# A change to a kernel

A Trainium2 kernel in Tile. Each change is traced through the code before it is run; then its result is given, and at the end why.

## The inputs

From the reference program:

~~~python
D_MODEL = 1024
BATCH = 1
SEQ = 512
DEPTH = 1
DEC_BATCH = 8
DEC_SEQ = 8
PAST_LEN = 1024
PAGE_SIZE = 128
GLA_HEADS = 4
GLA_DK = 64
GLA_DV = 128
GLA_QK = GLA_HEADS * GLA_DK
GLA_V = GLA_HEADS * GLA_DV
GLA_GATE_RANK = 16
GLA_GATE_NORM = 16.0
GLA_CHUNK = 64
DIL_HEADS = 8
DIL_HD = 64
DIL_W = DIL_HEADS * DIL_HD
DIL_PATTERNS = ((128, 1), (512, 4), (2048, 16))
DIL_WMAX = 2048
Q_BLOCK = 128
D_MIX = GLA_V + DIL_W
SPLIT_POINTS = (GLA_QK, 2 * GLA_QK, 2 * GLA_QK + GLA_V, 2 * GLA_QK + GLA_V + GLA_GATE_RANK,
                2 * GLA_QK + 2 * GLA_V + GLA_GATE_RANK, 2 * GLA_QK + 2 * GLA_V + GLA_GATE_RANK + DIL_W,
                2 * GLA_QK + 2 * GLA_V + GLA_GATE_RANK + 2 * DIL_W)
D_IN = 2 * GLA_QK + 2 * GLA_V + GLA_GATE_RANK + 3 * DIL_W
N_MEM = 256
MEM_HEADS = 4
MEM_HD = D_MODEL // MEM_HEADS
N_GROUPS = 4
EXP_PER_GROUP = 8
N_EXPERTS = N_GROUPS * EXP_PER_GROUP
TOP_K = 2
D_EXPERT = 512
MOE_BLOCK = 128
EPS = 1e-6
~~~

The reference program's inputs, by name, type and shape:

~~~text
x_prompt: float32 [1, 512, 1024]
x_sample: float32 [8, 8, 1024]
cache_swa_k: float32 [1, 8, 1024, 8, 64]
cache_swa_v: float32 [1, 8, 1024, 8, 64]
state_gla: float32 [1, 8, 4, 64, 128]
cache_mem_k: float32 [1, 8, 256, 4, 256]
cache_mem_v: float32 [1, 8, 256, 4, 256]
mem_prompt: float32 [1, 256, 1024]
g_norm1: float32 [1, 1024]
w_in: float32 [1, 1024, 3088]
w_gk2: float32 [1, 16, 256]
b_gk: float32 [1, 256]
g_gla_out: float32 [1, 128]
w_out: float32 [1, 1024, 1024]
g_norm2: float32 [1, 1024]
g_mem: float32 [1, 1024]
w_cq: float32 [1, 1024, 1024]
w_mk: float32 [1, 1024, 1024]
w_mv: float32 [1, 1024, 1024]
w_co: float32 [1, 1024, 1024]
g_norm3: float32 [1, 1024]
w_gr: float32 [1, 1024, 4]
b_gr: float32 [1, 4]
w_er: float32 [1, 1024, 32]
b_er: float32 [1, 32]
w_e1: float32 [1, 32, 1024, 512]
w_e3: float32 [1, 32, 1024, 512]
w_e2: float32 [1, 32, 512, 1024]
g_final: float32 [1024]
~~~

## The kernel

This version passes the check below. Parts that the changes do not touch are left out, as marked.

~~~python
import math
from contextlib import ExitStack
import numpy as np
import concourse.bass as bass
import concourse.tile as tile
from concourse import mybir
from concourse._compat import with_exitstack
F32 = mybir.dt.float32
F32R = mybir.dt.float32r
BF16 = mybir.dt.bfloat16
U8 = mybir.dt.uint8
I32 = mybir.dt.int32
AF = mybir.ActivationFunctionType
OP = mybir.AluOpType
AX = mybir.AxisListType
PSUM = bass.MemoryType.PSUM
T = 576
NP_ = 512
D = 1024
KT = 8
NEG = -1.0e30
# ... lines 22 to 25 left out
KEEP = [j for j in range(512) if j % 16 < 8] + list(range(512, 1024))
def _ln_count(d):
# ... lines 28 to 31 left out
    return np.where(c > 0, np.log(np.maximum(c, 1)), NEG)
def _constants():
    p = np.arange(128)
    c = {}
    same = (p[:, None] // 64) == (p[None] // 64)
    tri_p = (same & (p[:, None] <= p[None])) / 16.0
# ... lines 38 to 44 stand in the diff
    c["cst"] = np.concatenate([np.eye(128), tri_p, tri_s, strict, np.ones((128, 128)), iota, i32, rowmask8, bb2, bb4],
                              axis=1).astype(np.float32)
    masks = []
    j, i = p[:, None], p[None]
    for s in LEVELS:
        m = (j // (2 * s) == i // (2 * s)) & (j % (2 * s) < s)
        masks.append(m[:, p % (2 * s) >= s])
# ... lines 52 to 58 left out
    ds = 1024 + t[:, None] - np.asarray(KEEP)[None]
# ... lines 60 to 67 left out
C_ID, C_TP, C_TS, C_ST, C_ON, C_IO, C_I32, C_RM8, C_BB2, C_BB4, C_END = np.cumsum(
    [0, 128, 128, 128, 128, 128, 128, 32, 8, 2, 4]).tolist()
def _lay_out(inputs):
    f = {k: np.asarray(v) for k, v in inputs.items()}
    ca = np.ascontiguousarray
# ... lines 73 to 76 left out
    def stat(w):
        n = w.shape[1] // 128
        return ca(w.reshape(KT, 128, n, 128).transpose(2, 1, 0, 3))
    def mov(w):
        n = w.shape[1] // 256
        return ca(w.reshape(2, 4, 128, n, 256).transpose(3, 0, 2, 1, 4))
    a["xT"] = feat(x)
# ... lines 84 to 92 stand in the diff
    a["w_cq"] = stat(f["w_cq"][0])
    a["w_co"] = stat(f["w_co"][0])
    a["w_mk"] = stat(f["w_mk"][0])
    a["w_mv"] = mov(f["w_mv"][0])
# ... lines 97 to 104 stand in the diff
    a["kc"] = ca(k.transpose(0, 3, 2, 1))
    v = f["cache_swa_v"][0][:, KEEP].reshape(8, 6, 128, 512)
    a["vc"] = ca(v.transpose(0, 2, 1, 3))
    s = f["state_gla"][0].reshape(8, 2, 2, 64, 128)
    a["s0"] = ca(s.transpose(2, 3, 1, 0, 4).reshape(128, 2, 8, 128))
    mk = f["cache_mem_k"][0].reshape(2, 4, 256, 4, 2, 128)
    a["mkc"] = ca(mk.transpose(3, 0, 5, 1, 4, 2))
    mv = f["cache_mem_v"][0].reshape(2, 4, 2, 128, 4, 256)
# ... lines 113 to 120 stand in the diff
    "mv": (256, D), "gss": (128, 2, 8, 128),
}
def _gather(o):
    y = np.asarray(o["y"])
    kb = np.asarray(o["kbT"]).transpose(2, 1, 0).reshape(T, 8, 64)
    vb = np.asarray(o["vb"]).reshape(T, 8, 64)
    mk = np.asarray(o["mkT"]).transpose(2, 1, 0).reshape(1, 1, 256, 4, 256)
    gss = np.asarray(o["gss"]).reshape(2, 64, 2, 8, 128).transpose(3, 2, 0, 1, 4).reshape(1, 8, 4, 64, 128)
    return tuple(np.ascontiguousarray(v) for v in (
        y[:512].reshape(1, 512, D), y[512:].reshape(8, 8, D), kb[:512].reshape(1, 1, 512, 8, 64),
        vb[:512].reshape(1, 1, 512, 8, 64), np.asarray(o["gsp"]).reshape(1, 1, 4, 64, 128), mk,
        np.asarray(o["mv"]).reshape(1, 1, 256, 4, 256), kb[512:].reshape(1, 8, 8, 8, 64),
        vb[512:].reshape(1, 8, 8, 8, 64), gss))
@with_exitstack
def body(ctx: ExitStack, tc: tile.TileContext, I, O, dbg=None):
    nc = tc.nc
    pe, ve, ac, gp, sy = nc.tensor, nc.vector, nc.scalar, nc.gpsimd, nc.sync
    def pool(stack, name, bufs=1, side=None, **kw):
        if side is not None:
            kw["side"] = side
        return stack.enter_context(tc.tile_pool(name=name, bufs=bufs, **kw))
    ac.preload_act_table_set("natural_log_exp_and_others")
    const = pool(ctx, "const")
# ... lines 144 to 150 stand in the diff
    ones = cst[:, C_ON:C_ON + 128]
    def rsqrt(out, in_, n):
        ac.activation(out, in_, AF.Ln, bias=eps[0:out.shape[0], 0:1], scale=1.0 / n)
        ac.activation(out, out, AF.Exp, scale=-0.5)
# ... lines 155 to 158 left out
    def one():
        return sm.tile([128, 512], F32, name="sm")
    def pjt():
        return pj.tile([128, 512], F32, name="pj")
# ... lines 163 to 182 stand in the diff
            ve.tensor_tensor(lo, x, hi.bitcast(F32), op=OP.subtract)
        else:
            ac.activation(hi, x, AF.Copy, scale=g)
            ve.scalar_tensor_tensor(lo, x, g, hi.bitcast(F32), op0=OP.mult, op1=OP.subtract)
    def sumsq(acc, x, k, tmp_pool, bufs=2):
        if k == 0:
            ac.activation(acc, x, AF.Square)
        else:
            s = tmp_pool.tile([128, acc.shape[1]], F32, name="sqt", bufs=bufs)
            ac.activation(s, x, AF.Square)
            ve.tensor_tensor(acc, acc, s, op=OP.add)
    def norm_cols(acc, n, R, new):
        for c0 in range(0, n, 288):
            c1 = min(n, c0 + 288)
            p = new()[:, 0:c1 - c0]
            pe.matmul(p, lhsT=ones, rhs=acc[:, c0:c1], start=True, stop=True)
            rsqrt(R[:, c0:c1], p, D)
    def norm_rows(acc, n, R, new):
        nt = -(-n // 128)
        p = new()
        for i in range(nt):
            m = min(128, n - i * 128)
            pe.matmul(p[0:m, i:i + 1], lhsT=acc[:, i * 128:i * 128 + m], rhs=ones[:, 0:1], start=True, stop=True,
                      skip_group_check=True)
# ... lines 207 to 263 stand in the diff
    kbT = kvb.tile([128, 4, T], F32, name="kbT")
    vb = kvb.tile([128, 5, 512], F32, name="vb")
    oap = pool(kst, "oap")
    oaT = oap.tile([128, 4, T], F32, name="oaT")
    gst = ExitStack()
# ... lines 269 to 301 stand in the diff
            pe.matmul(p, lhsT=lrT[:, i * 128:i * 128 + m], rhs=wgk, start=True, stop=True)
            u = gl.tile([128, 256], F32, name="gu", bufs=2)[0:m]
            ac.activation(u, p, AF.Abs)
            ac.activation(u, u, AF.Exp, scale=-1.0)
            ac.activation(u, u, AF.Ln, bias=ones[0:m, 0:1])
            ve.scalar_tensor_tensor(la[0:m, i], p, 0.0, u, op0=OP.min, op1=OP.subtract)
# ... lines 308 to 325 left out
    rows = [slice(hh * 64, hh * 64 + 64) for hh in range(2)]
# ... lines 327 to 335 left out
        ve.tensor_tensor(kp, kp, k, op=OP.mult)
# ... lines 337 to 339 left out
        ve.tensor_tensor(qe, eb, q, op=OP.mult)
# ... lines 341 to 348 left out
        ds = [one(), one()]
# ... lines 350 to 393 left out
        for i0, i1, m in ((0, 4, 128), (4, 5, 64)):
# ... lines 395 to 441 left out
    def gla_norm(hp, src, m, i0, nt):
        for hh in range(2):
            x = src[hh][0:m, 0:nt * 128].rearrange("p (i c) -> p i c", c=128)
            o = gl.tile([128, 4, 128], F32, name="onrm", bufs=2)[0:m, 0:nt]
            ss = gl.tile([128, 4], F32, name="oss", bufs=2)[0:m, 0:nt]
            ac.activation(o, x, AF.Square)
            ve.tensor_reduce(ss, o, axis=AX.X, op=OP.add)
# ... lines 449 to 463 stand in the diff
        if n < 4:
            return lambda c, p: ve.scalar_tensor_tensor(qbT[:, n, c], p, 0.125, R1[:, c], op0=OP.mult, op1=OP.mult)
        return lambda c, p: ve.tensor_tensor(kbT[:, n - 4, c], p, R1[:, c], op=OP.mult)
    for n in (0, 4, 1, 5, 2, 6, 3, 7):
        proj_stat(wsplit(I["w_qkb"][n]), xhi, xlo, T, ev_qkb(n))
    gp.dma_start(O["kbT"], kbT)
    def ev_vb(cc, i, m, p):
# ... lines 471 to 491 left out
        L = (i + 1) * 128
# ... lines 493 to 498 left out
        ac.activation(P, P, AF.Exp, bias=mx[:, 1:2], accum_out=mx[:, 2:3])
        ve.reciprocal(mx[:, 3:4], mx[:, 2:3])
        ve.tensor_scalar(P, P, mx[:, 3:4], None, op0=OP.mult)
        tp = dps_("t", 1)[:, :L]
# ... lines 503 to 565 left out
        ac.activation(P, P, AF.Exp, bias=mx[:, 3:4], accum_out=mx[:, 4:5])
# ... lines 567 to 569 left out
        tp = dps_("q", 2)
# ... lines 571 to 573 left out
        tp = dps_("q", 2)
# ... lines 575 to 580 left out
    def dil_sample_values(pr, pT, mx):
# ... lines 582 to 598 left out
        ve.scalar_tensor_tensor(oc, ov[:, 128:256], mx[:, 7:8], oc, op0=OP.mult, op1=OP.add)
        tp = dps_("q", 2)
        pe.transpose(tp[:, 0:128], oc, ident)
        for hh in range(2):
            r = rows[hh]
            ve.tensor_copy(obT[r, :, 512 + pr * 16:528 + pr * 16].rearrange("p h (b t) -> p h b t", b=2),
                           tp[r, 0:128].rearrange("p (h b two t) -> p h b two t", h=4, b=2, two=2)[:, :, :, hh])
# ... lines 606 to 612 stand in the diff
        w = dil_sample_weights(i)
        dil_prompt(i, None if i else values)
        dil_sample_values(i, *w)
    mparts = [hilo.tile([128, KT, 256], F32R, name=n) for n in ("hi0", "lo0")]
    mhi, mlo = ([t[:, k] for k in range(KT)] for t in mparts)
    with ExitStack() as st:
        mp = pool(st, "memT", side="right")
        Rm = mp.tile([128, 256], F32, name="Rm")
        Rmt = mp.tile([128, 2], F32, name="Rmt")
# ... lines 622 to 628 stand in the diff
        norm_rows(acc, 256, Rmt, pjt)
        for n in range(8):
            proj_stat(wsplit(I["w_mk"][n]), mhi, mlo, 256,
# ... lines 632 to 638 stand in the diff
    for k in range(KT):
        split_tile(oaT[:, k] if k < 4 else obT[:, k - 4], mixhi[k], mixlo[k])
    if dbg:
        sy.dma_start(dbg["obT"], obT)
# ... lines 643 to 646 left out
    hT = hpool.tile([128, KT, T], F32, name="hT")
# ... lines 648 to 651 left out
    R2 = rpool.tile([128, T], F32, name="R1")
    acc2 = cp.tile([128, T], F32, name="acc")
# ... lines 654 to 718 left out
        tp = one()
# ... lines 720 to 734 left out
        tp = one()
# ... lines 736 to 756 left out
    acc_t = keep.tile([128, 5, D], F32, name="acc_t")
    nhi = keep.tile([128, 5, D], F32R, name="nhi")
    nlo = keep.tile([128, 5, D], F32R, name="nlo")
    posm = keep.tile([128, 5, 32], F32, name="posm")
    rgp = keep.tile([128, 5, 32, 4], F32R, name="rgp")
    cnt = keep.tile([128, 32], F32, name="cnt")
    wpa = pool(ctx, "experts_a", side="right")
    gp.memset(nhi[64:128, 4].bitcast(F32), 0.0)
# ... lines 765 to 836 stand in the diff
        ve.scalar_tensor_tensor(w1, e2, 1.0, sg_, op0=OP.add, op1=OP.mult)
# ... lines 838 to 845 stand in the diff
        ve.tensor_tensor(oh2, oh2, w2.to_broadcast(b32), op=OP.mult)
        ve.tensor_tensor(gm[:, :, :, 1], gm[:, :, :, 1], oh2, op=OP.add)
# ... lines 848 to 873 stand in the diff
    mw = pool(ws, "moe")
    xps = pool(ws, "xps", bufs=3, space=PSUM)
    hps = pool(ws, "hps", bufs=2, space=PSUM)
    cps = pool(ws, "cps", bufs=3, space=PSUM)
    iota = cst[:, C_IO:C_IO + 128]
    def xp_():
        return xps.tile([128, 512], F32, name="xp")
    def hp_():
        return hps.tile([128, 512], F32, name="hp")
    chunk = [0]
    def wchunk(src, n=2048):
        i = chunk[0] % (CHUNK_A + CHUNK_B)
        chunk[0] += 1
        w = (wpa if i < CHUNK_A else wpb).tile([128, 2048], F32, name=f"wc{i}")[:, 0:n]
        sy.dma_start(w, src)
        return w
    def dispatch(q):
        oh = mw.tile([128, 5, 256], F32R, name="oh", bufs=2)
        for e in range(0, 4, 2):
# ... lines 893 to 901 stand in the diff
        ps = xp_()
        for i in range(5):
            pe.matmul(ps[:, 0:8], lhsT=oh[:, i], rhs=rgp[:, i, 2 * p:2 * p + 2].rearrange("p e c -> p (e c)"),
                      start=(i == 0), stop=(i == 4))
        for e in range(2):
# ... lines 907 to 915 stand in the diff
                for i in range(5):
                    for s, src in enumerate((nhi, nlo)):
                        pe.matmul(ps[:, k * n:k * n + n], lhsT=src[:, i, kk * 128:kk * 128 + 128], rhs=oh[:, i],
                                  start=(k == 0 and i == 0 and s == 0), stop=(k == g - 1 and i == 4 and s == 1),
                                  skip_group_check=True)
            y = X[:, b * g:b * g + g]
            ps = ps.rearrange("p (a b) -> p a b", b=n)
            if b % 2:
                ac.activation(y, ps, AF.Copy)
            else:
                ve.tensor_copy(y, ps)
    def onehot_t(oh):
        oT = mw.tile([128, T], F32R, name="oT", bufs=2)
        for i0, i1 in ((0, 4), (4, 5)):
            ps = xp_()
            for i in range(i0, i1):
                m = 128 if i < 4 else 64
                pe.transpose(ps[:, (i - i0) * 128:(i - i0) * 128 + m], oh[0:m, i].bitcast(F32), ident[0:m, 0:m])
# ... lines 934 to 1040 stand in the diff
    arrays = _lay_out(inputs)
    nc = bacc.Bacc("TRN2", target_bir_lowering=False, num_devices=1)
    I = {n: nc.dram_tensor(n, a.shape, mybir.dt.from_np(a.dtype), kind="ExternalInput").ap() for n, a in arrays.items()}
    O = {n: nc.dram_tensor("o_" + n, s, F32, kind="ExternalOutput").ap() for n, s in OUTS.items()}
    with tile.TileContext(nc) as tc:
        body(tc, I, O)
    r = run_bass_kernel_spmd(nc, [arrays], core_ids=[0])
    return _gather({n: r.results[0]["o_" + n] for n in OUTS})
~~~

## The check

Each version is built for the chip and then run in the instruction-level simulator with its race detector on. The run must end, and the outputs must be finite and agree with the reference within bounds. A version can fail by a data race, a semaphore race, a deadlock, NaN or inf, wrong values, a read of memory that it has not written, or a refusal by the build. The simulator fills memory that was never written with NaN and refuses most reads of bytes that still belong to an earlier tile. Tile gives a tile its slot at its first write; tiles of one tag take their slots in the order in which the code first writes them, while other ready work may be reordered; a deadlock over slots is found when the kernel is built.

## Change 1, to the kernel above

~~~diff
--- before.py
+++ after.py
@@ -38,7 +38,7 @@
     tri_s = (((p[:, None] // 8) == (p[None] // 8)) & (p[:, None] <= p[None])) / 16.0
     strict = (p[:, None] < p[None]) * 1.0
     iota = np.broadcast_to(np.arange(128) + 1.0, (128, 128))
-    i32 = np.broadcast_to(np.arange(32) * 1.0, (128, 32))
+    i32 = np.broadcast_to(32.0 - np.arange(32), (128, 32))
     rowmask8 = (p[:, None] // 8 == np.arange(8)[None]) * 1.0
     bb2 = ((p[:, None] // 16) % 2 == np.arange(2)[None]) * 1.0
     bb4 = ((p[:, None] // 8) % 4 == np.arange(4)[None]) * 1.0
@@ -84,9 +84,10 @@
     a["memT"] = feat(f["mem_prompt"][0])
     w = f["w_in"][0]
     a["w_qka"] = stat(w[:, 0:512])
-    a["w_lr"] = ca(w[:, 1024:1040].reshape(KT, 128, 16).transpose(1, 0, 2))
-    a["w_va"] = mov(w[:, 512:1024])
-    a["w_ra"] = mov(w[:, 1040:1552])
+    va_lr = np.concatenate([w[:, 512:768], w[:, 1024:1040]], 1)
+    a["w_va0"] = ca(va_lr.reshape(2, 4, 128, 272).transpose(0, 2, 1, 3))
+    a["w_va1"] = mov(w[:, 768:1024])[0]
+    a["w_ra"] = stat(w[:, 1040:1552])
     a["w_qkb"] = stat(w[:, 1552:2576])
     a["w_vb"] = mov(w[:, 2576:3088])
     a["w_o"] = stat(f["w_out"][0])
@@ -97,8 +98,9 @@
     a["w_gk"] = np.concatenate([f["w_gk2"][0], f["b_gk"]], 0)
     cols = [f[n][0].reshape(KT, 128).T for n in ("g_norm1", "g_norm2", "g_norm3", "g_mem")]
     a["gcol"] = ca(np.stack(cols, 1))
-    a["g_gla"] = f["g_gla_out"]
+    a["g_gla"] = f["g_gla_out"].reshape(128, 1)
     a["g_fin"] = f["g_final"].reshape(1, D)
+    a["g_n3"] = f["g_norm3"]
     a["w_r"] = ca(np.concatenate([f["w_gr"][0], f["w_er"][0]], 1).reshape(KT, 128, 36).transpose(1, 0, 2))
     a["b_r"] = np.concatenate([f["b_gr"], f["b_er"]], 1)
     k = f["cache_swa_k"][0][:, KEEP].reshape(8, 768, 4, 128)
@@ -113,8 +115,8 @@
     a["mvc"] = ca(mv.transpose(4, 0, 3, 1, 2, 5))
     w13 = np.concatenate([f["w_e1"][0], f["w_e3"][0]], 2).reshape(32, 4, 2, 128, 1024)
     a["w13"] = ca(w13.transpose(0, 1, 3, 2, 4)).reshape(32, 4, 128, 2048)
-    w2 = f["w_e2"][0].reshape(32, 2, 2, 128, D)
-    a["w2"] = ca(w2.transpose(0, 1, 3, 2, 4)).reshape(32, 2, 128, 2048)
+    w2 = f["w_e2"][0].reshape(32, 4, 128, 2, 512)
+    a["w2"] = ca(w2.transpose(0, 3, 2, 1, 4)).reshape(32, 2, 128, 2048)
     return a
 OUTS = {
     "y": (T, D), "kbT": (128, 4, T), "vb": (T, 512), "gsp": (2, 128, 128), "mkT": (128, 8, 256),
@@ -144,7 +146,6 @@
     gcol = const.tile([128, 4, 8], F32, name="gcol")
     sy.dma_start(gcol, I["gcol"])
     cst = const.tile([128, C_END], F32, name="cst")
-    lmask = const.tile([128, 512], U8, name="lmask")
     eps = const.tile([128, 1], F32, name="eps")
     ve.memset(eps, EPS)
     ident = cst[:, C_ID:C_ID + 128]
@@ -163,20 +164,26 @@
     hilo = pool(ps1, "hilo")
     wpool = pool(ps1, "wpool")
     rpool = pool(ps1, "rpool")
+    lmask = rpool.tile([128, 512], U8, name="lmask")
     def acts():
         out = []
         for part in ("hi", "lo"):
             t = [hilo.tile([128, 4, T], F32R, name=f"{part}{i}") for i in range(2)]
             out.append([t[k // 4][:, k % 4] for k in range(KT)])
         return out
-    def wsplit(src, shape=(128, 8, 128)):
+    def wload(src, shape=(128, 8, 128)):
         w = wpool.tile(list(shape), F32, name="wst", bufs=2)
         sy.dma_start(w.rearrange("p a b -> p (a b)"), src.rearrange("p a b -> p (a b)"))
-        hi = wpool.tile(list(shape), F32R, name="whi", bufs=3)
-        lo = wpool.tile(list(shape), F32R, name="wlo", bufs=3)
+        return w
+    def wparts(w):
+        shape = w.shape
+        hi = wpool.tile(list(shape), F32R, name="whi", bufs=2)
+        lo = wpool.tile(list(shape), F32R, name="wlo", bufs=2)
         ac.activation(hi, w, AF.Copy)
         ve.tensor_tensor(lo, w, hi.bitcast(F32), op=OP.subtract)
         return hi, lo
+    def wsplit(src, shape=(128, 8, 128)):
+        return wparts(wload(src, shape))
     def split_tile(x, hi, lo, g=None):
         if g is None:
             ac.activation(hi, x, AF.Copy)
@@ -207,57 +214,65 @@
         for a, b, m in ((0, n // 128, 128), (n // 128, nt, n % 128)):
             if b > a:
                 rsqrt(R[0:m, a:b], p[0:m, a:b], D)
-    def proj_stat(w, xhi, xlo, n, evac, M=128, order=tuple(range(KT))):
+    def proj_stat(w, xhi, xlo, n, evac, new=None):
         whi, wlo = w
-        for c0 in range(0, n, 288):
-            c1 = min(n, c0 + 288)
-            p = pjt()[0:M, 0:c1 - c0]
-            for ki, k in enumerate(order):
+        cols = [slice(c0, min(n, c0 + 288)) for c0 in range(0, n, 288)]
+        for group in [cols] if new else [[c] for c in cols]:
+            ps = [(new or pjt)()[:, 0:c.stop - c.start] for c in group]
+            for k in range(KT):
                 for s, (a, b) in enumerate(((whi, xhi), (whi, xlo), (wlo, xhi))):
-                    pe.matmul(p, lhsT=a[:, k, :M], rhs=b[k][:, c0:c1], start=(ki == 0 and s == 0),
-                              stop=(ki == KT - 1 and s == 2))
-            evac(slice(c0, c1), p)
-    def proj_mov(src, xhi, xlo, n, evac):
+                    for c, p in zip(group, ps):
+                        pe.matmul(p, lhsT=a[:, k], rhs=b[k][:, c], start=(k == 0 and s == 0), stop=(k == KT - 1 and s == 2))
+            if evac is None:
+                return list(zip(group, ps))
+            for c, p in zip(group, ps):
+                evac(c, p)
+    def proj_mov(blocks, xhi, xlo, n, evac):
         nt = -(-n // 128)
-        for cc in range(src.shape[0]):
-            outs = [pjt() for _ in range(0, nt, 2)]
+        for cc, src in enumerate(blocks):
+            w = src.shape[-1]
+            if w > 256:
+                outs = [one()[:, 0:w] for _ in range(nt)]
+            else:
+                outs = [o[:, c:c + w] for o in [pjt() for _ in range(0, nt, 2)] for c in (0, 256)]
             for kh in range(2):
-                whi, wlo = wsplit(src[cc, kh], (128, 4, 256))
+                whi, wlo = wsplit(src[kh], (128, 4, w))
                 for i in range(nt):
                     m = min(128, n - i * 128)
-                    o = outs[i // 2][0:m, (i % 2) * 256:(i % 2) * 256 + 256]
+                    head, tail = (True, True) if w > 256 else (i % 2 == 0, i % 2 == 1 or i == nt - 1)
                     for k in range(4):
                         xk = kh * 4 + k
                         for s, (a, b) in enumerate(((xhi, whi), (xhi, wlo), (xlo, whi))):
-                            pe.matmul(o, lhsT=a[xk][:, i * 128:i * 128 + m], rhs=b[:, k, :],
-                                      start=(kh == 0 and k == 0 and s == 0 and i % 2 == 0),
-                                      stop=(kh == 1 and k == 3 and s == 2 and (i % 2 == 1 or i == nt - 1)),
-                                      skip_group_check=True)
+                            pe.matmul(outs[i][0:m], lhsT=a[xk][:, i * 128:i * 128 + m], rhs=b[:, k, :],
+                                      start=(kh == 0 and k == 0 and s == 0 and head),
+                                      stop=(kh == 1 and k == 3 and s == 2 and tail), skip_group_check=True)
             for i in range(nt):
                 m = min(128, n - i * 128)
-                evac(cc, i, m, outs[i // 2][0:m, (i % 2) * 256:(i % 2) * 256 + 256])
+                evac(cc, i, m, outs[i][0:m])
     R1 = rpool.tile([128, T], F32, name="R1")
     R1t = rpool.tile([128, 5], F32, name="R1t")
-    nR1t = rpool.tile([128, 5], F32, name="nR1t")
     xhi, xlo = acts()
     with ExitStack() as st:
         xp = pool(st, "xp", side="right")
         xT = xp.tile([128, KT, T], F32, name="xT")
+        w0 = wload(I["w_qka"][0])
         for k in range(KT):
             (sy if k % 2 else ac).dma_start(xT[:, k], I["xT"][:, k])
-        gp.dma_start(cst, I["cst"])
+        sy.dma_start(cst, I["cst"])
         lm = xp.tile([128, 512], F32, name="lm")
-        gp.dma_start(lm, I["lmask"])
+        ac.dma_start(lm, I["lmask"])
         gp.tensor_copy(lmask, lm)
+        w0 = wparts(w0)
+        w1 = wload(I["w_qka"][1])
         acc = xp.tile([128, T], F32, name="acc")
         for k in range(KT):
             split_tile(xT[:, k], xhi[k], xlo[k], gcol[:, 0, k:k + 1])
+        qp = [proj_stat(w0, xhi, xlo, T, None, one)]
         for k in range(KT):
             sumsq(acc, xT[:, k], k, xp)
-        norm_cols(acc, T, R1, one)
-        norm_rows(acc, T, R1t, one)
-        for i, m in ((slice(0, 4), 128), (slice(4, 5), 64)):
-            ve.tensor_scalar(nR1t[0:m, i], R1t[0:m, i], -1.0, None, op0=OP.mult)
+        qp.append(proj_stat(wparts(w1), xhi, xlo, T, None, one))
+        norm_cols(acc, T, R1, pjt)
+        norm_rows(acc, T, R1t, pjt)
     kst = ExitStack()
     kvb = pool(kst, "kvb")
     qbT = kvb.tile([128, 4, T], F32, name="qbT")
@@ -269,33 +284,52 @@
     gl = pool(gst, "gla", side="right")
     qkaT = gl.tile([128, 4, T], F32, name="qkaT")
     va = gl.tile([128, 5, 512], F32, name="va")
-    gs = gl.tile([128, 5, 512], F32, name="gs")
+    gT = gl.tile([128, 4, T], F32, name="gT")
     lrT = gl.tile([17, T], F32, name="lrT")
     wgk = gl.tile([17, 256], F32, name="wgk")
-    ggla = gl.tile([128, 128], F32, name="ggla")
+    ggla = gl.tile([128, 1], F32, name="ggla")
+    lrt = gl.tile([128, 5, 16], F32, name="lrt")
     s0 = gl.tile([128, 2, 8, 128], F32, name="s0")
+    wr = rpool.tile([128, KT, 36], F32, name="wr")
+    br = rpool.tile([128, 36], F32, name="br")
+    g3b = rpool.tile([128, D], F32, name="g3b")
+    gp.dma_start(g3b, I["g_n3"].to_broadcast([128, D]))
+    gp.dma_start(wr, I["w_r"])
+    gp.dma_start(br, I["b_r"].to_broadcast([128, 36]))
+    gp.tensor_tensor(wr, wr, gcol[:, 2, :, None].to_broadcast([128, KT, 36]), op=OP.mult)
     gp.dma_start(wgk, I["w_gk"])
-    gp.dma_start(ggla, I["g_gla"].to_broadcast([128, 128]))
+    gp.dma_start(ggla, I["g_gla"])
     gp.dma_start(s0, I["s0"])
     ve.memset(lrT, 1.0)
-    proj_stat(wsplit(I["w_lr"], (128, 8, 16)), xhi, xlo, T,
-              lambda c, p: ve.tensor_tensor(lrT[0:16, c], p, R1[0:16, c], op=OP.mult), M=16)
-    for n in range(4):
-        proj_stat(wsplit(I["w_qka"][n]), xhi, xlo, T, lambda c, p: ve.scalar_tensor_tensor(
-            qkaT[:, n, c], p, 0.125 if n < 2 else 1.0, R1[:, c], op0=OP.mult, op1=OP.mult))
+    for n in range(2):
+        for c, p in qp[n]:
+            ve.scalar_tensor_tensor(qkaT[:, n, c], p, 0.125, R1[:, c], op0=OP.mult, op1=OP.mult)
+    for n in range(2, 4):
+        proj_stat(wsplit(I["w_qka"][n]), xhi, xlo, T,
+                  lambda c, p: ve.tensor_tensor(qkaT[:, n, c], p, R1[:, c], op=OP.mult))
     def ev_va(cc, i, m, p):
-        ac.activation(va[0:m, i, cc * 256:cc * 256 + 256], p, AF.Copy, scale=R1t[0:m, i:i + 1])
-    def ev_gs(cc, i, m, p):
-        u = gl.tile([128, 256], F32, name="su", bufs=2)[0:m]
-        ac.activation(u, p, AF.Exp, scale=nR1t[0:m, i:i + 1])
-        ac.activation(u, u, AF.Ln, bias=ones[0:m, 0:1])
-        ac.activation(u, u, AF.Exp, scale=-1.0)
-        g = gs[0:m, i, cc * 256:cc * 256 + 256]
-        ve.scalar_tensor_tensor(g, p, R1t[0:m, i:i + 1], u, op0=OP.mult, op1=OP.mult)
-        g = g.rearrange("p (h d) -> p h d", h=2)
-        gp.tensor_tensor(g, g, ggla[0:m, None, :].to_broadcast([m, 2, 128]), op=OP.mult)
+        ac.activation(va[0:m, i, cc * 256:cc * 256 + 256], p[:, 0:256], AF.Copy, scale=R1t[0:m, i:i + 1])
+        if cc == 0:
+            ve.tensor_scalar(lrt[0:m, i], p[:, 256:272], R1t[0:m, i:i + 1], None, op0=OP.mult)
+    def ev_gT(n):
+        def ev(c, p):
+            g = gT[:, n, c]
+            ve.tensor_tensor(g, p, R1[:, c], op=OP.mult)
+            u = gl.tile([128, 288], F32, name="su", bufs=2)
+            ac.activation(u, g, AF.Exp, scale=-1.0)
+            ac.activation(u, u, AF.Ln, bias=ones[:, 0:1])
+            ac.activation(u, u, AF.Exp, scale=-1.0)
+            ve.scalar_tensor_tensor(g, g, ggla[:, 0:1], u, op0=OP.mult, op1=OP.mult)
+        return ev
     def gla_gates():
         la = gl.tile([128, 5, 256], F32, name="la", tag="lat")
+        p = one()
+        for i in range(4):
+            pe.transpose(p[0:16, i * 128:(i + 1) * 128], lrt[:, i], ident)
+        ac.activation(lrT[0:16, 0:512], p[0:16], AF.Copy)
+        p = one()
+        pe.transpose(p[0:16, 0:64], lrt[0:64, 4], ident[0:64, 0:64])
+        ac.activation(lrT[0:16, 512:T], p[0:16, 0:64], AF.Copy)
         for i in range(5):
             m = 128 if i < 4 else 64
             p = one()[0:m, 0:256]
@@ -449,15 +483,16 @@
             rsqrt(ss, ss, 128)
             ve.tensor_tensor(o, x, ss[:, :, None].to_broadcast([m, nt, 128]), op=OP.mult)
             h = 2 * hp + hh
-            ve.tensor_tensor(o, o, gs[0:m, i0:i0 + nt, h * 128:h * 128 + 128], op=OP.mult)
             p = one()
             for i in range(nt):
                 pe.transpose(p[:, i * 128:i * 128 + m], o[:, i], ident[0:m, 0:m])
             w = (nt - 1) * 128 + m
-            ac.activation(oaT[:, h, i0 * 128:i0 * 128 + w], p[:, 0:w], AF.Copy)
+            c = slice(i0 * 128, i0 * 128 + w)
+            ve.tensor_tensor(oaT[:, h, c], p[:, 0:w], gT[:, h, c], op=OP.mult)
+    proj_mov([I["w_va0"], I["w_va1"]], xhi, xlo, T, ev_va)
     gla_gates()
-    proj_mov(I["w_va"], xhi, xlo, T, ev_va)
-    proj_mov(I["w_ra"], xhi, xlo, T, ev_gs)
+    for n in range(4):
+        proj_stat(wsplit(I["w_ra"][n]), xhi, xlo, T, ev_gT(n))
     gla(0)
     gla(1)
     def ev_qkb(n):
@@ -606,7 +641,7 @@
     def ev_vb(cc, i, m, p):
         ac.activation(vb[0:m, i, cc * 256:cc * 256 + 256], p, AF.Copy, scale=R1t[0:m, i:i + 1])
     def values():
-        proj_mov(I["w_vb"], xhi, xlo, T, ev_vb)
+        proj_mov([I["w_vb"][0], I["w_vb"][1]], xhi, xlo, T, ev_vb)
         gp.dma_start(O["vb"][0:512].rearrange("(i p) c -> p i c", p=128), vb[:, 0:4])
         gp.dma_start(O["vb"][512:T], vb[0:64, 4])
     for i in range(4):
@@ -622,7 +657,7 @@
         acc = mp.tile([128, 256], F32, name="macc")
         for k in range(KT):
             mT = mp.tile([128, 256], F32, name="mT", bufs=2)
-            gp.dma_start(mT, I["memT"][:, k])
+            sy.dma_start(mT, I["memT"][:, k])
             split_tile(mT, mhi[k], mlo[k], gcol[:, 3, k:k + 1])
             sumsq(acc, mT, k, mp, 1)
         norm_cols(acc, 256, Rm, pjt)
@@ -632,7 +667,7 @@
                       lambda c, p: ve.tensor_tensor(mkT[:, n], p, Rm, op=OP.mult))
         def ev_mv(cc, i, m, p):
             ac.activation(mv[0:m, i, cc * 256:cc * 256 + 256], p, AF.Copy, scale=Rmt[0:m, i:i + 1])
-        proj_mov(I["w_mv"], mhi, mlo, 256, ev_mv)
+        proj_mov([I["w_mv"][i] for i in range(4)], mhi, mlo, 256, ev_mv)
         gp.dma_start(O["mkT"], mkT)
         gp.dma_start(O["mv"].rearrange("(i p) c -> p i c", p=128), mv)
     mixhi, mixlo = acts()
@@ -765,72 +800,89 @@
     gp.memset(nlo[64:128, 4].bitcast(F32), 0.0)
     with ExitStack() as st:
         rp = pool(st, "route")
-        wr = rp.tile([128, KT, 36], F32, name="wr")
-        br = rp.tile([128, 36], F32, name="br")
-        gp.dma_start(wr, I["w_r"])
-        gp.dma_start(br, I["b_r"].to_broadcast([128, 36]))
-        acc3 = rp.tile([128, T], F32, name="acc3")
+        acc3 = rp.tile([128, 640], F32, name="acc3")
+        gp.memset(acc3[:, T:640], 1.0)
         R3t = rp.tile([128, 5], F32, name="R3t")
         lg = one()
         for n in range(KT):
             proj_stat(wsplit(I["w_co"][n]), ohi, olo, T,
                       lambda c, p: ve.tensor_tensor(hT[:, n, c], hT[:, n, c], p, op=OP.add))
-            hg = rp.tile([128, T], F32, name="hg", bufs=2)
-            ac.activation(hg, hT[:, n], AF.Copy, scale=gcol[:, 2, n:n + 1])
-            sumsq(acc3, hT[:, n], n, rp)
-            cs = slice(n * 128, n * 128 + 128)
-            for x, put in ((hT[:, n], 0), (hg, 1)):
-                for i0, i1, m in ((0, 4, 128), (4, 5, 64)):
-                    tp = one()
-                    for i in range(i0, i1):
-                        pe.transpose(tp[0:m, (i - i0) * 128:(i - i0) * 128 + 128], x[:, i * 128:i * 128 + m], ident)
-                    v = tp[0:m, 0:(i1 - i0) * 128].rearrange("p (i c) -> p i c", c=128)
-                    if put:
-                        ac.activation(nhi[0:m, i0:i1, cs], v, AF.Copy)
-                        ve.tensor_tensor(nlo[0:m, i0:i1, cs], v, nhi[0:m, i0:i1, cs].bitcast(F32), op=OP.subtract)
-                    else:
-                        ac.activation(acc_t[0:m, i0:i1, cs], v, AF.Copy)
+            if n < KT - 1:
+                sumsq(acc3[:, 0:T], hT[:, n], n, rp, 1)
+            else:
+                last = rp.tile([128, 640], F32, name="sqt")
+                gp.memset(last[:, T:640], 1.0)
+                ac.activation(last[:, 0:T], hT[:, n], AF.Square)
             for i in range(5):
                 m = 128 if i < 4 else 64
-                pe.matmul(lg[0:m, i * 36:i * 36 + 36], lhsT=hg[:, i * 128:i * 128 + m], rhs=wr[:, n],
+                pe.matmul(lg[0:m, i * 36:i * 36 + 36], lhsT=hT[:, n, i * 128:i * 128 + m], rhs=wr[:, n],
                           start=(n == 0 and i == 0), stop=(n == KT - 1 and i == 4), skip_group_check=True)
-        norm_rows(acc3, T, R3t, one)
+            if n == KT - 1:
+                p = one()
+                for i in range(5):
+                    for a in (acc3, last):
+                        pe.matmul(p[:, i:i + 1], lhsT=a[:, i * 128:i * 128 + 128], rhs=ones[:, 0:1], start=(a is acc3),
+                                  stop=(a is last), skip_group_check=True)
+                rsqrt(R3t, p[:, 0:5], D)
+            cs = slice(n * 128, n * 128 + 128)
+            for i0, i1, m in ((0, 4, 128), (4, 5, 64)):
+                tp = one()
+                for i in range(i0, i1):
+                    pe.transpose(tp[0:m, (i - i0) * 128:(i - i0) * 128 + 128], hT[:, n, i * 128:i * 128 + m], ident)
+                a = acc_t[0:m, i0:i1, cs]
+                ac.activation(a, tp[0:m, 0:(i1 - i0) * 128].rearrange("p (i c) -> p i c", c=128), AF.Copy)
+                hg = rp.tile([128, 4, 128], F32, name="hg", bufs=2)[0:m, 0:i1 - i0]
+                gp.tensor_tensor(hg, a, g3b[0:m, None, cs].to_broadcast([m, i1 - i0, 128]), op=OP.mult)
+                ac.activation(nhi[0:m, i0:i1, cs], hg, AF.Copy)
+                ve.tensor_tensor(nlo[0:m, i0:i1, cs], hg, nhi[0:m, i0:i1, cs].bitcast(F32), op=OP.subtract)
         _n = [0]
         def rt(*shape):
             _n[0] += 1
             return rp.tile([128] + list(shape), F32, name=f"rt{_n[0]}")
         L = rt(5, 36)
         ve.memset(L, 0.0)
-        ve.memset(R3t[64:128, 4:5], 0.0)
-        for i in range(5):
-            m = 128 if i < 4 else 64
-            ve.scalar_tensor_tensor(L[0:m, i], lg[0:m, i * 36:i * 36 + 36], R3t[0:m, i:i + 1], br[0:m], op0=OP.mult,
-                                    op1=OP.add)
-        i32 = cst[:, C_I32:C_I32 + 32]
+        for i0, i1, m in ((0, 4, 128), (4, 5, 64)):
+            v = lg[0:m, i0 * 36:i1 * 36].rearrange("p (i e) -> p i e", e=36)
+            ve.tensor_tensor(L[0:m, i0:i1], v, R3t[0:m, i0:i1, None].to_broadcast([m, i1 - i0, 36]), op=OP.mult)
+        ve.tensor_tensor(L, L, br[:, None].to_broadcast([128, 5, 36]), op=OP.add)
+        rev = cst[:, C_I32:C_I32 + 32]
         def first_max(x, w):
-            m, eq, idx, oh = rt(5, 1), rt(5, w), rt(5, 1), rt(5, w)
+            m, t, tm = rt(5, 1), rt(5, w), rt(5, 1)
             b = [128, 5, w]
             ve.tensor_reduce(m, x, axis=AX.X, op=OP.max)
-            ve.tensor_tensor(eq, x, m.to_broadcast(b), op=OP.is_equal)
-            ve.scalar_tensor_tensor(eq, eq, -100.0, i32[:, None, 0:w].to_broadcast(b), op0=OP.mult, op1=OP.add)
-            ve.tensor_reduce(idx, eq, axis=AX.X, op=OP.min)
-            ve.tensor_scalar(idx, idx, 100.0, None, op0=OP.add)
-            ve.tensor_tensor(oh, i32[:, None, 0:w].to_broadcast(b), idx.to_broadcast(b), op=OP.is_equal)
-            return m, oh
+            ve.tensor_tensor(t, x, m.to_broadcast(b), op=OP.is_equal)
+            ve.tensor_tensor(t, t, rev[:, None, 0:w].to_broadcast(b), op=OP.mult)
+            ve.tensor_reduce(tm, t, axis=AX.X, op=OP.max)
+            return m, t, tm.to_broadcast(b)
         gl_, el = L[:, :, 0:4], L[:, :, 4:36]
-        mg, ohg = first_max(gl_, 4)
+        mg, tg, tgm = first_max(gl_, 4)
+        ve.tensor_tensor(tg, tg, tgm, op=OP.is_lt)
+        sel, sel2, oh1, oh2 = rt(5, 32), rt(5, 32), rt(5, 32), rt(5, 32)
+        ve.scalar_tensor_tensor(sel.rearrange("p i (g e) -> p i g e", g=4),
+                                tg[:, :, :, None].to_broadcast([128, 5, 4, 8]), NEG,
+                                el.rearrange("p i (g e) -> p i g e", g=4), op0=OP.mult, op1=OP.add)
+        m1, t1, t1m = first_max(sel, 32)
+        ve.tensor_tensor(oh1, t1, t1m, op=OP.is_equal)
+        ve.scalar_tensor_tensor(sel2, oh1, NEG, sel, op0=OP.mult, op1=OP.add)
+        m2, t2, t2m = first_max(sel2, 32)
+        ve.tensor_tensor(oh2, t2, t2m, op=OP.is_equal)
+        M, Mc = rt(5, 32), rt(6, 32)
+        ve.tensor_tensor(M, oh1, oh2, op=OP.add)
+        gp.memset(M[64:128, 4], 0.0)
+        gp.memset(Mc[:, 0], 0.0)
+        for i in range(5):
+            ve.tensor_tensor(Mc[:, i + 1], Mc[:, i], M[:, i], op=OP.add)
+        ps = one()
+        pe.matmul(ps[:, 0:160], lhsT=cst[:, C_ST:C_ST + 128], rhs=M.rearrange("p i e -> p (i e)"), start=True, stop=False,
+                  skip_group_check=True)
+        pe.matmul(ps[:, 0:192], lhsT=ones, rhs=Mc.rearrange("p i e -> p (i e)"), start=False, stop=True,
+                  skip_group_check=True)
+        ve.scalar_tensor_tensor(posm, ps[:, 0:160].rearrange("p (i e) -> p i e", e=32), 1.0, M, op0=OP.add, op1=OP.mult)
+        ve.tensor_copy(cnt, ps[:, 160:192])
         eg, sg_ = rt(5, 4), rt(5, 1)
         ve.tensor_tensor(eg, gl_, mg.to_broadcast([128, 5, 4]), op=OP.subtract)
         ac.activation(eg, eg, AF.Exp)
         ve.tensor_reduce(sg_, eg, axis=AX.X, op=OP.add)
-        ve.tensor_scalar(ohg, ohg, 1.0, -NEG, op0=OP.subtract, op1=OP.mult)
-        sel = rt(5, 32)
-        ve.tensor_tensor(sel.rearrange("p i (g e) -> p i g e", g=4), el.rearrange("p i (g e) -> p i g e", g=4),
-                         ohg[:, :, :, None].to_broadcast([128, 5, 4, 8]), op=OP.add)
-        m1, oh1 = first_max(sel, 32)
-        sel2 = rt(5, 32)
-        ve.scalar_tensor_tensor(sel2, oh1, NEG, sel, op0=OP.mult, op1=OP.add)
-        m2, oh2 = first_max(sel2, 32)
         e2, w1, w2 = rt(5, 1), rt(5, 1), rt(5, 1)
         ve.tensor_tensor(e2, m2, m1, op=OP.subtract)
         ac.activation(e2, e2, AF.Exp)
@@ -838,8 +890,6 @@
         ve.reciprocal(w1, w1)
         ve.tensor_tensor(w1, w1, R3t[:, :, None], op=OP.mult)
         ve.tensor_tensor(w2, w1, e2, op=OP.mult)
-        M = rt(5, 32)
-        ve.tensor_tensor(M, oh1, oh2, op=OP.add)
         gm = rt(5, 32, 2)
         b32 = [128, 5, 32]
         ve.tensor_tensor(gm[:, :, :, 1], oh1, w1.to_broadcast(b32), op=OP.mult)
@@ -848,26 +898,9 @@
         ve.tensor_tensor(gm[:, :, :, 0], M, R3t[:, :, None].to_broadcast(b32), op=OP.mult)
         ve.tensor_copy(rgp[:, :, :, 0:2], gm)
         ve.tensor_tensor(rgp[:, :, :, 2:4], gm, rgp[:, :, :, 0:2].bitcast(F32), op=OP.subtract)
-        ps = one()
-        for i in range(5):
-            m = 128 if i < 4 else 64
-            for i2 in range(i + 1):
-                k = 128 if i2 < 4 else 64
-                a = cst[0:k, C_ST:C_ST + m] if i2 == i else ones[0:k, 0:m]
-                pe.matmul(ps[0:m, i * 32:i * 32 + 32], lhsT=a, rhs=M[0:k, i2], start=(i == 0 and i2 == 0), stop=False,
-                          skip_group_check=True)
-        for i in range(5):
-            k = 128 if i < 4 else 64
-            pe.matmul(ps[:, 160:192], lhsT=ones[0:k], rhs=M[0:k, i], start=False, stop=(i == 4), skip_group_check=True)
-        gp.memset(posm, 0.0)
-        for i0, i1, m in ((0, 4, 128), (4, 5, 64)):
-            v = ps[0:m, i0 * 32:i1 * 32].rearrange("p (i e) -> p i e", e=32)
-            ve.scalar_tensor_tensor(posm[0:m, i0:i1], v, 1.0, M[0:m, i0:i1], op0=OP.add, op1=OP.mult)
-        ve.tensor_copy(cnt, ps[:, 160:192])
         if dbg:
             sy.dma_start(dbg["posm"], posm)
             sy.dma_start(dbg["gm"], gm)
-            pass
     ps1.close()
     ws = ctx.enter_context(ExitStack())
     wpb = pool(ws, "experts_b")
@@ -893,9 +926,7 @@
             ve.tensor_tensor(oh[:, :, e * 64:e * 64 + 128].rearrange("p i (e s) -> p i e s", e=2),
                              iota[:, None, None, 0:64].to_broadcast([128, 5, 2, 64]),
                              posm[:, :, 4 * q + e:4 * q + e + 2, None].to_broadcast([128, 5, 2, 64]), op=OP.is_equal)
-        X = mw.tile([128, KT, 256], F32, name="X", bufs=2)
-        gather(oh, X, 256)
-        return oh, X
+        return oh, mw.tile([128, KT, 256], F32, name="X", bufs=2)
     def scales(p, oh):
         oT = onehot_t(oh)
         sv = mw.tile([128, 2], F32, name="sv", bufs=2)
@@ -907,9 +938,9 @@
             ve.tensor_reduce(sv[rows[e]], ps[rows[e], e * 4:e * 4 + 4].rearrange("p (a b) -> p b a", a=2), axis=AX.X,
                              op=OP.add)
         return sv, oT
-    def gather(oh, X, n):
+    def gather(oh, X, n, banks=None):
         g = 512 // n
-        for b in range(KT // g):
+        for b in range(KT // g) if banks is None else banks:
             ps = xp_()
             for k in range(g):
                 kk = b * g + k
@@ -934,107 +965,139 @@
             w = 512 if i0 == 0 else 64
             ac.activation(oT[:, i0 * 128:i0 * 128 + w], ps[:, 0:w], AF.Copy)
         return oT
-    def mlp(X, sv, src13, src2, slots):
+    def mlp(X, sv, w13, w2, slots, before=lambda q: None, between=lambda: None, last=False):
         n = range(len(slots))
         H = [hp_(), hp_()]
         for q in range(4):
-            wq = [wchunk(src13(q, e)).rearrange("p (k c) -> p k c", k=2) for e in n]
+            before(q)
+            wq = [w13(q, e) for e in n]
             for k2 in range(2):
                 k = q * 2 + k2
                 for c in range(2):
                     for e in n:
-                        pe.matmul(H[c][slots[e]], lhsT=X[:, k, slots[e]], rhs=wq[e][:, k2, c * 512:c * 512 + 512],
-                                  start=(k == 0), stop=(k == KT - 1))
+                        pe.matmul(H[c][slots[e]], lhsT=X[:, k, slots[e]], rhs=wq[e](k2, c), start=(k == 0),
+                                  stop=(k == KT - 1))
+        between()
         sg = mw.tile([128, 512], F32, name="sg", bufs=1)
         ac.activation(sg, H[0], AF.Silu, scale=sv[:, 0:1])
+        if last:
+            tc.keep_in_program_order(ac.preload_act_table_set("natural_log_exp_and_others"))
         ve.scalar_tensor_tensor(sg, H[1], sv[:, 1:2], sg, op0=OP.mult, op1=OP.mult)
         ps = xp_()
         for j in range(4):
             pe.transpose(ps[:, j * 128:j * 128 + 128], sg[:, j * 128:j * 128 + 128], ident)
         hT_ = mw.tile([128, 4, 128], F32, name="hT_", bufs=1)
         ve.tensor_copy(hT_.rearrange("p a b -> p (a b)"), ps)
-        Y = [hp_(), hp_()]
-        for c2 in range(2):
-            wq = [wchunk(src2(c2, e)).rearrange("p (k c) -> p k c", k=2) for e in n]
-            for k2 in range(2):
-                j = c2 * 2 + k2
-                for c in range(2):
-                    for e in n:
-                        pe.matmul(Y[c][slots[e]], lhsT=hT_[:, j, slots[e]], rhs=wq[e][:, k2, c * 512:c * 512 + 512],
-                                  start=(j == 0), stop=(j == 3))
-        yhi = mw.tile([128, 2, 512], F32R, name="yhi", bufs=1)
-        ylo = mw.tile([128, 2, 512], F32R, name="ylo", bufs=1)
+        out = []
         for c in range(2):
-            split_tile(Y[c], yhi[:, c], ylo[:, c])
-        return yhi, ylo
-    def combine(yhi, ylo, oT):
-        for i in range(5):
-            m = 128 if i < 4 else 64
-            for c in range(2):
+            Y = hp_()
+            wq = [w2(c, e) for e in n]
+            for j in range(4):
+                for e in n:
+                    pe.matmul(Y[slots[e]], lhsT=hT_[:, j, slots[e]], rhs=wq[e](j), start=(j == 0), stop=(j == 3))
+            yhi = mw.tile([128, 512], F32R, name=f"yhi{c}", bufs=1)
+            ylo = mw.tile([128, 512], F32R, name=f"ylo{c}", bufs=1)
+            split_tile(Y, yhi, ylo)
+            out.append((yhi, ylo))
+        return out
+    def combine(y, oT, after=lambda i, c: None):
+        for c in range(2):
+            for i in range(5):
+                m = 128 if i < 4 else 64
                 ps = cps.tile([128, 512], F32, name="cp")[0:m]
-                for s, y in enumerate((yhi, ylo)):
-                    pe.matmul(ps, lhsT=oT[:, i * 128:i * 128 + m], rhs=y[:, c], start=(s == 0), stop=(s == 1))
+                for s in range(2):
+                    pe.matmul(ps, lhsT=oT[:, i * 128:i * 128 + m], rhs=y[c][s], start=(s == 0), stop=(s == 1))
                 a = acc_t[0:m, i, c * 512:c * 512 + 512]
                 ve.tensor_tensor(a, a, ps, op=OP.add)
-    nxt = dispatch(0)
+                after(i, c)
+    def load13(e, q, h):
+        w = wchunk(I["w13"][e + h, q]).rearrange("p (k c) -> p k c", k=2)
+        return lambda k2, c: w[:, k2, c * 512:c * 512 + 512]
+    def load2(e, c, h):
+        w = wchunk(I["w2"][e + h, c]).rearrange("p (j c) -> p j c", j=4)
+        return lambda j: w[:, j]
+    def overflow():
+        nb = mw.tile([128, 33], F32, name="nb")
+        nbi = mw.tile([128, 33], I32, name="nbi")
+        tb = mw.tile([128, 32], F32, name="tb")
+        ve.tensor_scalar(nb[:, 0:32], cnt, 64.0, None, op0=OP.is_gt)
+        for j in range(1, 4):
+            ve.tensor_scalar(tb, cnt, 64.0 + 128 * j, None, op0=OP.is_gt)
+            ve.tensor_tensor(nb[:, 0:32], nb[:, 0:32], tb, op=OP.add)
+        ve.tensor_reduce(nb[:, 32:33], nb[:, 0:32], axis=AX.X, op=OP.add)
+        ve.tensor_copy(nbi, nb)
+        total = nc.values_load(nbi[0:1, 32:33], min_val=0, max_val=128)
+        with tc.If(total > 0):
+            off = mw.tile([128, 1], F32, name="off")
+            with tc.For_i(0, 32) as e:
+                ve.memset(off, 64.0)
+                n_e = nc.values_load(nbi[0:1, bass.ds(e, 1)], min_val=0, max_val=4)
+                def piece(src):
+                    w = mw.tile([128, 512], F32, name="sg", bufs=1)
+                    sy.dma_start(w, src.rearrange("e p c -> p (e c)"))
+                    return w
+                with tc.For_i(0, n_e):
+                    pe_ = mw.tile([128, 5, 1], F32, name="pe_")
+                    ve.tensor_copy(pe_, posm[:, :, bass.ds(e, 1)])
+                    ve.tensor_tensor(pe_, pe_, off[:, None, :].to_broadcast([128, 5, 1]), op=OP.subtract)
+                    rg = mw.tile([128, 5, 4], F32R, name="rg")
+                    ve.tensor_copy(rg, rgp[:, :, bass.ds(e, 1)].rearrange("p i e c -> p i (e c)").bitcast(F32))
+                    ohe = mw.tile([128, 5, 256], F32R, name="oh", bufs=2)[:, :, 0:128]
+                    ve.tensor_tensor(ohe, iota[:, None].to_broadcast([128, 5, 128]), pe_.to_broadcast([128, 5, 128]),
+                                     op=OP.is_equal)
+                    Xe = mw.tile([128, KT, 256], F32, name="X", bufs=2)[:, :, 0:128]
+                    gather(ohe, Xe, 128)
+                    oT = onehot_t(ohe)
+                    sv = mw.tile([128, 2], F32, name="sv", bufs=2)
+                    ps = xp_()
+                    for i in range(5):
+                        pe.matmul(ps[:, 0:4], lhsT=ohe[:, i], rhs=rg[:, i], start=(i == 0), stop=(i == 4))
+                    ve.tensor_reduce(sv, ps[:, 0:4].rearrange("p (a b) -> p b a", a=2), axis=AX.X, op=OP.add)
+                    def o13(q, _):
+                        return lambda k2, c: piece(I["w13"][bass.ds(e, 1), q][:, :, (2 * k2 + c) * 512:(2 * k2 + c + 1) * 512])
+                    def o2(c, _):
+                        return lambda j: piece(I["w2"][bass.ds(e, 1), c][:, :, j * 512:(j + 1) * 512])
+                    combine(mlp(Xe, sv, o13, o2, [slice(0, 128)]), oT)
+                    ve.tensor_scalar(off, off, 128.0, None, op0=OP.add)
+    nxt, done = dispatch(0), None
     for p in range(16):
         if p % 2 == 0:
             oh, X = nxt
+        w13 = {(q, h): load13(2 * p, q, h) for q in range(4) for h in range(2)}
+        w2 = {(c, h): load2(2 * p, c, h) for c in range(2) for h in range(2)}
+        if p == 8:
+            combine(*done)
+            done = None
+            overflow()
+        if p % 2 == 0 and p < 14:
+            nxt = dispatch(p // 2 + 1)
+        def between():
+            if done:
+                combine(*done)
+            if p % 2 == 0 and p < 14:
+                gather(*nxt, 256)
+        def first(q):
+            if p == 0:
+                gather(oh, X, 256, [q])
         c = slice((p % 2) * 128, (p % 2) * 128 + 128)
         sv, oT = scales(p, oh[:, :, c])
-        y = mlp(X[:, :, c], sv, lambda q, e: I["w13"][2 * p + e, q], lambda q, e: I["w2"][2 * p + e, q], rows)
-        if p % 2 == 0 and p < 14:
-            nxt = dispatch(p // 2 + 1)
-        combine(*y, oT)
+        y = mlp(X[:, :, c], sv, lambda q, h: w13[q, h], lambda c, h: w2[c, h], rows, first, between, p == 15)
+        done = y, oT
     gf = wchunk(I["g_fin"].to_broadcast([128, D]), D)
-    nb = mw.tile([128, 33], F32, name="nb")
-    nbi = mw.tile([128, 33], I32, name="nbi")
-    tb = mw.tile([128, 32], F32, name="tb")
-    ve.tensor_scalar(nb[:, 0:32], cnt, 64.0, None, op0=OP.is_gt)
-    for j in range(1, 4):
-        ve.tensor_scalar(tb, cnt, 64.0 + 128 * j, None, op0=OP.is_gt)
-        ve.tensor_tensor(nb[:, 0:32], nb[:, 0:32], tb, op=OP.add)
-    ve.tensor_reduce(nb[:, 32:33], nb[:, 0:32], axis=AX.X, op=OP.add)
-    ve.tensor_copy(nbi, nb)
-    total = nc.values_load(nbi[0:1, 32:33], min_val=0, max_val=128)
-    with tc.If(total > 0):
-        off = mw.tile([128, 1], F32, name="off")
-        with tc.For_i(0, 32) as e:
-            ve.memset(off, 64.0)
-            n_e = nc.values_load(nbi[0:1, bass.ds(e, 1)], min_val=0, max_val=4)
-            with tc.For_i(0, n_e):
-                pe_ = mw.tile([128, 5, 1], F32, name="pe_")
-                ve.tensor_copy(pe_, posm[:, :, bass.ds(e, 1)])
-                ve.tensor_tensor(pe_, pe_, off[:, None, :].to_broadcast([128, 5, 1]), op=OP.subtract)
-                rg = mw.tile([128, 5, 4], F32R, name="rg")
-                ve.tensor_copy(rg, rgp[:, :, bass.ds(e, 1)].rearrange("p i e c -> p i (e c)").bitcast(F32))
-                oh = mw.tile([128, 5, 256], F32R, name="oh", bufs=2)[:, :, 0:128]
-                ve.tensor_tensor(oh, iota[:, None].to_broadcast([128, 5, 128]), pe_.to_broadcast([128, 5, 128]),
-                                 op=OP.is_equal)
-                X = mw.tile([128, KT, 256], F32, name="X", bufs=2)[:, :, 0:128]
-                gather(oh, X, 128)
-                oT = onehot_t(oh)
-                sv = mw.tile([128, 2], F32, name="sv", bufs=2)
-                ps = xp_()
-                for i in range(5):
-                    pe.matmul(ps[:, 0:4], lhsT=oh[:, i], rhs=rg[:, i], start=(i == 0), stop=(i == 4))
-                ve.tensor_reduce(sv, ps[:, 0:4].rearrange("p (a b) -> p b a", a=2), axis=AX.X, op=OP.add)
-                y = mlp(X, sv, lambda q, _: I["w13"][bass.ds(e, 1), q].rearrange("e p c -> p (e c)"),
-                        lambda q, _: I["w2"][bass.ds(e, 1), q].rearrange("e p c -> p (e c)"), [slice(0, 128)])
-                combine(*y, oT)
-                ve.tensor_scalar(off, off, 128.0, None, op0=OP.add)
-    ss = mw.tile([128, 5], F32, name="ss")
-    for i in range(5):
+    ss = mw.tile([128, 5, 2], F32, name="ss")
+    def finish(i, c):
         m = 128 if i < 4 else 64
-        sq = mw.tile([128, KT, 256], F32, name="X", bufs=2).rearrange("p a b -> p (a b)")[:, 0:D]
-        ac.activation(sq[0:m], acc_t[0:m, i], AF.Square, accum_out=ss[0:m, i:i + 1])
-    for i0, i1, m in ((0, 4, 128), (4, 5, 64)):
-        rsqrt(ss[0:m, i0:i1], ss[0:m, i0:i1], D)
-    for i in range(5):
-        m = 128 if i < 4 else 64
-        a = acc_t[0:m, i]
-        ve.scalar_tensor_tensor(a, a, ss[0:m, i:i + 1], gf[0:m], op0=OP.mult, op1=OP.mult)
-        (sy if i % 2 else ac).dma_start(O["y"][i * 128:i * 128 + m], a)
+        a, r = acc_t[0:m, i], ss[0:m, i, 0:1]
+        sq = mw.tile([128, KT, 256], F32, name="X", bufs=2).rearrange("p a b -> p (a b)")[0:m, 0:512]
+        ac.activation(sq, a[:, c * 512:c * 512 + 512], AF.Square, accum_out=ss[0:m, i, c:c + 1])
+        if c:
+            ve.tensor_tensor(r, r, ss[0:m, i, 1:2], op=OP.add)
+            rsqrt(r, r, D)
+            for h, eng in ((0, gp), (1, ve)):
+                z = slice(h * 512, h * 512 + 512)
+                eng.scalar_tensor_tensor(a[:, z], a[:, z], r, gf[0:m, z], op0=OP.mult, op1=OP.mult)
+                (sy if i % 2 else ac).dma_start(O["y"][i * 128:i * 128 + m, z], a[:, z])
+    combine(y, oT, finish)
 def kernel(**inputs):
     import concourse.bacc as bacc
     from concourse.bass_utils import run_bass_kernel_spmd
~~~

### Trace

1. The hunks, in order.
- `i32` becomes 32 minus the index.
- Layouts: `w_va0` holds 272 columns (256 of v, 16 low-rank), `w_ra` turns stationary, `g_gla` becomes a column, `g_n3` is new, `w2` is regrouped as (c, p, j, 512).
- `lmask` moves to `rpool`; `wsplit` splits into `wload` and `wparts`, with `whi`/`wlo` at 2 buffers.
- `proj_stat` gains `new`; `proj_mov` takes blocks, and a wide block uses `one()` per row tile.
- The first two q projections move before the norm, in four `sm` banks.
- The gate is stored transposed as `gT`; `lrt` is transposed into `lrT`.
- `mT` loads move to sync.
- Routing: padded `acc3` and `last`, scaled `wr`, new `first_max`, cumulative `Mc`.
- MoE: chunk loads come first, combine is delayed by one pair, overflow runs at p = 8, the final norm is per row tile.

2. Host layouts. `va_lr.reshape(2, 4, 128, 272).transpose(0, 2, 1, 3)` gives [2,128,4,272], so `src[kh]` is [128,4,272], as `wsplit(src[kh], (128, 4, w))` expects. `mov(...)[0]` gives [2,128,4,256]. `w2` becomes [32, c, 128, j, 512]; `load2` reads `"p (j c) -> p j c", j=4`, so `w[:, j]` is rows j*128.. and output columns c*512... All agree.

3. Early q projections: can four held `sm` tiles starve the norm? `proj_stat(w0, ..., None, one)` makes two tiles of 288 columns, each a bank, and the second call two more. They are read only after `R1`. `norm_cols(acc, T, R1, pjt)` and `norm_rows(..., pjt)` take the other tag, and no `one()` call stands between. The evacuation then frees all four. `w0` and `w1` fill the two `wst` slots, and `wparts(w0)` is emitted before its matmuls. No cycle here, given four `sm` slots; the pool's count is in left-out lines.

4. The wide `proj_mov`. With w = 272 and nt = 5, `outs` is five `one()` tiles, all open until both `kh` halves are done. That needs five `sm` slots, while `pj` needs three in the narrow form: eight banks in all, which is exactly PSUM. The line that sets the count is left out, so no fault can be shown. With head and tail True, tile i starts at kh=0, k=0, s=0 and stops at kh=1, k=3, s=2. For w = 256, i=1 has no start, but i=0 cleared the whole bank. The Trainium skill's PSUM page says a start clears bits over the bank on the quadrants written, so i=1 overwrites first and then adds. At i=4 it starts a fresh bank.

5. Low-rank path: who writes `lrT`? `ve.memset(lrT, 1.0)` first, leaving row 16 at one. `ev_va` at cc=0 writes `lrt[0:m, i]` for i = 0..4. `gla_gates` transposes four [128,16] tiles into columns 0..511 and `lrt[0:64, 4]` into 64 more. It now comes after `proj_mov`, so every byte it reads is written.

6. Gate. `ev_gT(n)` writes `gT[:, n, c]` for both 288-column pieces: x·g_gla·sigmoid(x). Partition is the head's value index, so the [128,1] `ggla` is right. In `gla_norm`, `oaT = p * gT` over columns i0*128.. of width 512 or 64. One PSUM input, legal for VectorE.

7. Router norm. Could padding columns bring NaN? `gp.memset(acc3[:, T:640], 1.0)` and the same on `last` cover 576..639. Row-tile 4 rows 64..127 then sum to 256, giving a finite `R3t` of about 2. The pairs (`acc3` start, `last` stop) run one column after another; each start clears bits but not earlier data, and no earlier column is added to again. `sqt` is one tag with one slot, sized to the larger tile; n = 7 writes it after the add of n = 6.

8. Logits. `wr` is multiplied by g_norm3 on GpSimd from SBUF only, so `hT @ wr` equals the earlier `hg @ wr`. `acc_t` gets the transposed h, `hg` multiplies it by `g3b`, and nhi/nlo split that. The rows of tile 4 above 64 are still zeroed in `nhi`/`nlo`.

9. `first_max`. rev is 32, 31, ..., 1; equality times rev, then max, picks the lowest index. For groups `tg < tgm` is one on the others, and NEG is added there; the chosen group gets zero. oh1 is t1 == t1m; a tie keeps one entry. sel2 subtracts the first, and seven experts of the group remain. Correct.

10. Padding rows now have a nonzero `gm`, unlike before. Does it leak? `gp.memset(M[64:128, 4], 0.0)` makes `posm` zero there, iota starts at 1, so `oh` is zero for those rows and finite `rgp` contributes nothing. In overflow, 0 − 64 matches no iota either.

11. Positions. `strict` on M gives ranks within a tile with start=True on columns 0..159; `ones` on `Mc` adds counts of earlier tiles. Columns 160..191 have cleared bits, so `Mc[:, 5]` overwrites and becomes `cnt`. `Mc[:, 0]` is memset and the rest are chained.

12. MoE slots. Each p loads 8 + 4 = 12 chunks. At p = 8 the loads stand before `overflow()`, whose If is one discrete unit. If fewer than 12 slots existed, a load would wait for matmuls behind the If. The counts are left out, yet space can hold 12: about 65 KB of `keep`, 3.4 KB of constants and 44 KB of `mw` leave about 98 KiB of 208. This phase barely grows, and `lmask` leaves `const`.

13. Lifetimes. At p=0 `first(q)` gathers bank q just before k = 2q, 2q+1 are read. `between` combines p−1 before yhi/ylo (one slot each) are rewritten. `oT` has two slots: p−1 and p. At p = 8 `combine(*done)` precedes overflow, so yhi is free; overflow's `X` and `oh` take the second slot while pair 8's sit in the first. At p = 14 and 15 no new dispatch happens.

14. Overflow pieces. `(2 * k2 + c) * 512` matches the load13 slice k2*1024 + c*512. Each `sg` piece is written and read before the next; the real `sg` is read by the transposes before w2 pieces arrive. No hold across.

15. `finish`. ss[...,0] comes at c=0, ss[...,1] at c=1, then they are summed and normalised. GpSimd and VectorE scale disjoint halves, all SBUF. `tc.keep_in_program_order` is a builder call whose meaning the lines do not show.

16. Forecast: no printed line yields a fault. The riskiest access is the five-bank `outs` in `sm`, whose slot count is unseen; next are the chunk slots ahead of the If. For the new padding rows the closing line is `gp.memset(M[64:128, 4], 0.0)`. A pass is expected.

Verdict before the run: it passes the check (chance of passing: 77 in 100).

### Result

The version was refused by the build.

~~~text
ValueError: I-9875: Engine Pool is invalid for TensorScalarPtr instruction. Must be DVE. A scalar_tensor_tensor runs only on the Vector engine (DVE), and the compiler refuses the program. Use nc.vector.scalar_tensor_tensor
  line 1109, in kernel: body(tc, I, O)
  line 1100, in body: combine(y, oT, finish)
  line 1012, in combine: after(i, c)
  line 1098, in finish: eng.scalar_tensor_tensor(a[:, z], a[:, z], r, gf[0:m, z], op0=OP.mult, op1=OP.mult)
~~~

## Trying a fix

The build refuses line 1098, in `finish`: `scalar_tensor_tensor` becomes a TensorScalarPtr instruction, which Pool cannot run and only the Vector engine can. The change set this off with `for h, eng in ((0, gp), (1, ve)):`, whose first round has `eng` equal to `gp`; before it, only `ve` scaled the rows. The first `finish(i, 1)` reaches the call while the kernel is being built. Step 15 checked disjoint halves and memory, but not the engine. A repair that keeps this product on GpSimd has to form `a * r * gf` there for columns 0 to 511 by an operation that engine has. Two `gp.tensor_tensor` products with `r` broadcast do so and keep the split; giving both halves to `ve` would undo it. No other printed `gp` call uses `scalar_tensor_tensor`.

~~~diff
--- before.py
+++ after.py
@@ -1096,5 +1096,9 @@
             for h, eng in ((0, gp), (1, ve)):
                 z = slice(h * 512, h * 512 + 512)
-                eng.scalar_tensor_tensor(a[:, z], a[:, z], r, gf[0:m, z], op0=OP.mult, op1=OP.mult)
+                if h == 0:
+                    eng.tensor_tensor(a[:, z], a[:, z], r.to_broadcast([m, 512]), op=OP.mult)
+                    eng.tensor_tensor(a[:, z], a[:, z], gf[0:m, z], op=OP.mult)
+                else:
+                    eng.scalar_tensor_tensor(a[:, z], a[:, z], r, gf[0:m, z], op0=OP.mult, op1=OP.mult)
                 (sy if i % 2 else ac).dma_start(O["y"][i * 128:i * 128 + m, z], a[:, z])
     combine(y, oT, finish)
~~~

GpSimd now issues only `tensor_tensor`, a form the version already builds with a broadcast input, as for `hg`. The product order is unchanged, all operands lie in SBUF, and no tile is added. The second product waits for the first through the same bytes of `a`. The remaining risk is what the early refusal hid: the five `sm` tiles of the wide block, the space for `g3b`, and the chunk slots around the overflow unit. A pass is likelier than not. Chance of passing: 80 in 100.

The patched version passed the check.

The pass confirms that only the engine and instruction pair in `finish` stood in the way; the patched version was not run on a chip. The patch cures the fault for the check and keeps the split, with GpSimd on the low half. It gives up the single instruction there: two dependent products replace it. Giving both halves to `ve` would also mend it, at the cost of that split. No other hunk was tested alone.

## Why change 1 failed

The rule comes from the message: a scalar_tensor_tensor belongs to the Vector engine, and the refusal goes by engine and instruction. Operand memory plays no part, since `acc_t`, `ss` and `gf` are SBUF tiles. Before the change the same product was written as `ve.scalar_tensor_tensor` for whole rows, which kept it legal.

On a chip. The build refuses this version, so no program exists and nothing reaches a chip.

The trace in hindsight. Step 15 went wrong: "GpSimd and VectorE scale disjoint halves, all SBUF." It checked memory and overlap, and did not ask whether GpSimd accepts the instruction. The line binding `gp` to `scalar_tensor_tensor` was printed. In the printed code every other scalar_tensor_tensor is on `ve`, while `gp` does `tensor_tensor`, `tensor_copy`, `memset` and DMA; this new pair called for a legality check. That pattern is a warning, not the rule itself, which the message states.

Step 16 is therefore false where it says that "no printed line yields a fault", and it named the wrong riskiest places, the `sm` slots and the chunk slots; the patched version leaves both untouched.

Step 14 is right, and the printed lines say why: each o13 `piece` is a `sg` tile of [128, 512], and `wq = [w13(q, e) for e in n]` only makes closures, so each piece is loaded when its matmul is written. Step 7 says that rows 64..127 of row tile 4 sum to 256, which is right: each gets 128 ones from each of `acc3` and `last`.

To carry over. When a change moves an elementwise instruction to another engine, as with `eng` taking `gp` and then `ve`, check that engine and instruction pair itself, not only the operands' memory: scalar_tensor_tensor is refused on Pool.
